# A change to a kernel

A Trainium2 kernel in raw Bass. Each change is traced through the code before it is run; then its result is given, and at the end why.

## The inputs

From the reference program:

~~~python
D_MODEL = 1024
BATCH = 1
SEQ = 256
DEPTH = 2
DH = 64
QBLK = 128
NSA_HEADS = 8
NSA_GROUPS = 2
NSA_R = NSA_HEADS // NSA_GROUPS
L_CMP = 32
D_CMP = 16
CMP_HIDDEN = 128
L_SLC = 64
N_SEL = 8
WINDOW = 512
MLA_HEADS = 4
MLA_NOPE = 64
MLA_ROPE = 32
MLA_V = 64
MLA_Q_LORA = 384
MLA_KV_LORA = 128
ROPE_THETA = 10000.0
FOX_HEADS = 4
XA_HEADS = 4
MEM_LEN = 256
D_FF = 4 * D_MODEL
T5_BUCKETS = 32
T5_MAX_DIST = 128
NSA_W = NSA_HEADS * DH
NSA_KV = NSA_GROUPS * DH
MLA_W = MLA_HEADS * MLA_V
FOX_W = FOX_HEADS * DH
XA_W = XA_HEADS * DH
IN_SIZES = (NSA_W, NSA_KV, NSA_KV, NSA_KV, NSA_KV, NSA_KV, NSA_KV, 3 * NSA_HEADS,
            MLA_Q_LORA, MLA_KV_LORA, MLA_ROPE,
            FOX_W, FOX_W, FOX_W, FOX_HEADS)
N_IN = sum(IN_SIZES)
DN_ALPHA = (2 * DEPTH) ** 0.25
DN_BETA = (8 * DEPTH) ** -0.25
LN_EPS = 1e-5
RMS_EPS = 1e-6
NEG = -1e30
FORCE = 1e4
BRANCH_W = D_MODEL // 2
N_BRANCHES = 3
POOL_WINDOWS = (2, 4, 8, 16)
POOL_GROUPS = 4
RET_HEADS = 4
RET_CHUNK = 128
def setup_inputs(seed=0):
    out = dict(first_inputs(seed))
    for name, value in second_inputs(seed + 1).items():
        if name != "x":
            out[name + "_2"] = value
    return out
def setup_inputs(seed=0):
    import zlib
    import numpy as np
    out = dict(_drawn_inputs(seed))
    spreads = {}
    factors = {'cmp_pe': 6.588,
     'mla_q_norm': 8.0,
     'mla_kv_norm': 8.0,
     'b_ada_2': 4.66,
     'pool_scale_2': 3.999,
     'ret_norm_g_2': 6.827,
     'rwkv_w2_2': 7.319,
     'rwkv_a0_2': 7.826,
     'rwkv_k_k_2': 3.738,
     'rwkv_k_a_2': 3.877,
     'rwkv_ln_w_2': 7.105,
     'rwkv_ln_b_2': 43.423}
    for name, (base, spread) in spreads.items():
        noise = np.random.default_rng([zlib.crc32(name.encode()), seed]).standard_normal(out[name].shape)
        drawn = base * np.exp(spread * noise) if base else spread * noise
        out[name] = __import__('jax').numpy.asarray(drawn.astype(out[name].dtype))
    for name, factor in factors.items():
        out[name] = (out[name] * factor).astype(out[name].dtype)
    return out
~~~

## The kernel

This version passes the check below. Parts that the changes do not touch are left out, as marked.

~~~python
import collections
from contextlib import ExitStack
import numpy as np
import concourse.bass as bass
from concourse import mybir
F32 = mybir.dt.float32
I32 = mybir.dt.int32
F32R = mybir.dt.float32r
ALU = mybir.AluOpType
ACT = mybir.ActivationFunctionType
AX = mybir.AxisListType.X
L = 2
# ... lines 13 to 18 left out
    table, at = {}, 0
# ... lines 20 to 31 left out
C2O, C2N = offsets(C2)
# ... lines 33 to 52 left out
NARROW = {"misc": 512, "rw6": 1024}
FIRST = """misc fq fk fv cq0 cq1 nq0 nq1 kskw vsvw cmpk cmpv g0_0 g0_1 g0_2 g0_3 g1_0 g1_1 g1_2
# ... lines 55 to 57 left out
SECOND = """rw6 rw0 rw1 rw2 rw3 rw4 rw5 rq0 rq1 rk0 rk1 u0 u1 rv0 rv1 rg0 rg1 pg0 pg1
         wg0 wg1 h0_0 h0_1 h0_2 h0_3 h1_0 h1_1 h1_2 h1_3 h2_0 h2_1 h2_2 h2_3 bw0_0 bw0_1 bw1_0 bw1_1
         bw2_0 bw2_1 out0 out1 out2 out3"""
LATER = FIRST.replace("misc fq", "fq misc")
PLAN = [(l, key, NARROW.get(key, PW)) for parts in ((FIRST, LATER), (SECOND, SECOND)) for l in range(L)
        for key in parts[l].split()]
PIECE = {(l, key): n for n, (l, key, width) in enumerate(PLAN)}
WINDOWED = FIRST.split()
POOL_LOW = set(WINDOWED[WINDOWED.index("cq1"):WINDOWED.index("mix2")])
def low_on_pool(n):
# ... lines 68 to 74 stand in the diff
    if key in ("misc", "fq", "fk", "fv", "xq", "xo") or key[0:2] in ("rw", "rq", "rk", "rv", "rg", "pg", "wg") \
            or key in ("u0", "u1"):
        return n + 1
    if key in LAST_PAIR:
        return PIECE[l, LAST_PAIR[key]]
# ... lines 80 to 88 left out
    def now(self):
        return self.sem, self.n
    def mark(self, *name):
        self.table[name if len(name) > 1 else name[0]] = (self.sem, self.n)
# ... lines 93 to 102 left out
    def wait_ge(self, sem, n):
        if self.met.get(id(sem), 0) < n:
            self.met[id(sem)] = n
            self.e.wait_ge(sem, n)
# ... lines 107 to 124 left out
    def take(self, w, *name, keep=False):
        b = self.order.pop(0)
        if not keep:
            self.order.append(b)
        return self.hold(w, b, name)
# ... lines 130 to 147 left out
    def free(self, name, at):
        self.freed.setdefault(name, {})[id(at[0])] = at
def v(ap, **k):
    names = list(k)
    return ap.rearrange("p (" + " ".join(names) + ") -> p " + " ".join(names), **{a: b for a, b in k.items() if b})
def f32(a):
    return a.bitcast(F32)
class Mem:
    def __init__(self, nc, ctx):
        def sb(stack, name, cols):
            return stack.enter_context(nc.sbuf_tensor(name, [128, cols], F32))[:, :]
# ... lines 159 to 164 left out
        self.X = pair(ctx, "X", k=8, n=256)
        self.cg = cg = sb(ctx, "cg", CGN)
        G = lambda n: cg[:, CGO[n][0]:CGO[n][1]]
# ... lines 168 to 171 left out
        self.x3 = v(x, t=2, c=1024)
        self.small = sb(ctx, "small", 160)
# ... lines 174 to 178 left out
        self.cst = v(sb(ctx, "cst", 36 * L), l=L, c=36)
        s1 = ExitStack()
        S = lambda n, c: sb(s1, n, c)
# ... lines 182 to 189 left out
        self.bias = v(S("bias", 2048), h=8, k=256)
        self.rows = rows = S("rows", 2048)
        xh = S("xh", 2048)
        self.xh3 = v(xh, t=2, c=1024)
# ... lines 194 to 244 left out
        S = lambda n, c: sb(s2, n, c)
        self.c2 = c2 = S("c2", C2O["dm"][0])
# ... lines 247 to 250 left out
        self.grow = S("grow", 1024)
        self.mt = S("mt", 1024)
# ... lines 253 to 257 left out
        self.bt = v(S("bt_", 1024), c=4, n=256)
        self.kt = v(S("kt_", 1024), c=4, n=256)
# ... lines 260 to 265 left out
        self.sc2 = S("sc2", 160)
# ... lines 267 to 271 left out
        self.dm = v(late[:, 0:1536], h=4, n=384)
        self.pm0 = v(late[:, 1536:2560], g=4, n=256)
        self.pm1 = v(late[:, 2560:3072], g=4, n=128)
        self.fgr = self.AR.rearrange("p c n a k -> p (c n a k)")[:, 0:1024]
# ... lines 276 to 283 left out
        self.Z = [Zone(Z) for Z in zs]
# ... lines 285 to 288 left out
        self.xs = v(z(10, 4), t=2, c=1024)
        self.turn = [z(n, 1) for n in range(14, 18)]
# ... lines 291 to 337 left out
def jobs2():
    names = [f"{n}{j}" for n in ("rq", "rk", "u", "rv", "rg", "pg", "wg") for j in range(2)]
    first = [[n] for n in names]
# ... lines 341 to 363 left out
class Engines:
    def __init__(self, nc, ctx, A, out):
        sem = lambda n: ctx.enter_context(nc.semaphore(n))
        self.A, self.out = A, out
        self.mem = Mem(nc, ctx)
        self.psum = Psum(ctx.enter_context(nc.psum_tensor("ps", [128, 8, 512], F32)))
# ... lines 370 to 375 left out
        self.at = collections.defaultdict(lambda: (None, 0))
        self.done = collections.defaultdict(lambda: (None, 0))
# ... lines 378 to 382 left out
        self.here = {n: Arrival(s, self.at) for n, s in self.sems.items() if n not in
                     ("tensor", "vector", "scalar", "gpsimd")}
    def raw(self, n):
# ... lines 386 to 388 left out
def tensor_program(w, K):
    e, M, P, ps, at, done = w.e, K.mem, K.tensor, K.psum, K.at, K.done
    ident, ui, X = M.ident, M.ui, M.X
# ... lines 392 to 397 left out
    def turn(o, a):
        return e.transpose(o, a, ident[0:a.shape[0], 0:a.shape[0]])
# ... lines 400 to 403 left out
    def gemmT(l, name, key, xT, x_at, widths=(128, 128), nk=8, k0=0, ncol=256, col0=0, frees=True):
# ... lines 405 to 431 left out
    def gemmN(l, name, key, xT, x_at, ncol=256):
# ... lines 433 to 443 left out
    def wide(l, name, key, j, xT, x_at, first=True, last=True, tiles=(0, 1)):
        kh, ch = j // 2, j % 2
# ... lines 446 to 460 left out
    def wide_all(l, name, keys, xT, x_at, first=True, last=True):
# ... lines 462 to 467 left out
    def turn_x(src, name, *x_at):
        for i in range(2):
            for c in range(0, 8, 2):
                t = ps[(*name, c // 2)] if i else ps.take(w, *name, c // 2, keep=True)
                w.wait_ge(*at[x_at[c // 4][i]])
                for m in range(2):
                    last = turn(t[:, (m * 2 + i) * 128:(m * 2 + i + 1) * 128], src[:, i, (c + m) * 128:(c + m + 1) * 128])
                if i:
                    last.then_inc(*P(*name, c // 2))
                    ps.give(*name, c // 2)
# ... lines 478 to 509 left out
        nt, S = key_tiles(u), M.Sr[slot(l, u)]
# ... lines 511 to 726 left out
        for ch in range(2):
# ... lines 728 to 776 left out
    def job2(l, name):
        if name[0] == "h":
            gemm_half(l, name[0:4], name[0:4], int(name[5]), X, ("X", "h", l))
        elif name == "pr":
            P.mark("X read", l)
        elif name[0:2] == "bw":
            bq, hf, m = int(name[2]), int(name[4]), int(name[6])
            gemmT(l, ("bw", bq, 2 * hf + m), name[0:5], X, ("PR", l), nk=4, k0=4 * bq, ncol=512, col0=256 * m, frees=m == 1)
        elif name[0:2] in ("rg", "pg", "wg"):
            gemmT(l, name, name, X, ("X", "h", l))
        else:
            gemmN(l, name, name, X, ("X", "h", l))
    def retention_scores(l, h):
        Z = M.Z[l]
        t = ps.take(w, "ST", h, l)
        for i in range(2):
            w.wait_ge(*at["qT", i, l])
            w.wait_ge(*at["kT", i, l])
        mm(t[:, 0:256], Z.kTr[:, h, 0:128], Z.qTr[:, h, :], True, True)
# ... lines 796 to 802 stand in the diff
        jobs.fill()
        w2a2 = M.v2b[:, 512:1024]
        w.wait_ge(*at["v2b", l])
# ... lines 806 to 819 left out
        for c in range(4):
            last = mm(t[0:8, 0:256], M.hsel[:, c, :], M.kt[:, c, :], c == 0, c == 3)
# ... lines 822 to 945 left out
        Z = M.Z[l]
# ... lines 947 to 953 left out
        Z = M.Z[l]
# ... lines 955 to 1053 left out
def vector_program(w, K):
    e, M, V, ps, at, done = w.e, K.mem, K.vector, K.psum, K.at, K.done
    X, x3, xh3, small, ui = M.X, M.x3, M.xh3, M.small, M.ui
# ... lines 1057 to 1059 left out
    def split_to(n, half=1):
        while state["split"] <= min(2 * n + half, 2 * len(PLAN) - 1):
            m, h = divmod(state["split"], 2)
            state["split"] += 1
            if not low_on_pool(m):
                raw, (hi, lo), c = K.raw(m), K.part(m), PLAN[m][2] // 2
                w.wait_ge(*at["hi", m, h])
                e.tensor_tensor(lo[:, h * c:h * c + c], raw[:, h * c:h * c + c], f32(hi[:, h * c:h * c + c]),
                                ALU.subtract).then_inc(*V("low", m, h))
    def use(l, key):
        split_to(ahead(PIECE[l, key]))
    def use_half(l, name):
        key, m = name.split(".")
        split_to(PIECE[l, key] + 1 + int(m))
    def bank(*name):
        w.wait_ge(*done[name if len(name) > 1 else name[0]])
        return ps[name]
    def low(raw, hl, *name):
        return e.tensor_tensor(hl[1], raw, f32(hl[0]), ALU.subtract).then_inc(*V(*name))
# ... lines 1079 to 1081 left out
    def residual(l, name, i, ch):
        o, t = x3[:, i, ch * 512:(ch + 1) * 512], bank(name, i, ch, l)
        e.scalar_tensor_tensor(out=o, in0=o, scalar=ALPHA, in1=t[:, :], op0=ALU.mult, op1=ALU.add).then_inc(*V())
        ps.free((name, i, ch, l), V.now())
        w.wait_ge(*V.now())
        stats(i, ch)
    def stats(i, ch):
        q = 64 + 24 * i + 6 * ch
        e.bn_stats(small[:, q:q + 6], x3[:, i, ch * 512:(ch + 1) * 512]).then_inc(*V())
    def variance(l, n, i):
        s, name = small, f"ln{n}"
        w.wait_ge(*V.now())
        e.bn_aggr(s[:, 24 + 2 * i:26 + 2 * i], s[:, 64 + 24 * i:76 + 24 * i]).then_inc(*V())
        w.wait_ge(*V.now())
        e.tensor_scalar(s[:, 28 + i:29 + i], s[:, 25 + 2 * i:26 + 2 * i], 1e-5, None, ALU.add).then_inc(*V("var", name, i, l))
# ... lines 1097 to 1109 left out
    def add_and_norm(l, name, n, following):
        for i in range(2):
            for ch in range(2):
                residual(l, name, i, ch)
                if i and ch == 0:
                    normalize(l, n, 0)
                    split_to(following, 0)
            variance(l, n, i)
        normalize(l, n, 1)
        split_to(following)
# ... lines 1120 to 1126 left out
    def turned(src, dst, g, b, raws):
        for c in range(0, 8, 2):
            raw = v(raws[c // 2], c=2, n=256)
            if c % 4 == 0:
                t = bank(*src, c // 2)
                for m in range(2):
                    e.tensor_scalar(raw[:, m, :], t[:, m * 256:(m + 1) * 256], g[:, c + m:c + m + 1],
                                    b[:, c + m:c + m + 1], ALU.mult, ALU.add).then_inc(*V("Xraw", *dst, c // 2))
                ps.free((*src, c // 2), V.now())
        for c in range(0, 8, 2):
            raw = v(raws[c // 2], c=2, n=256)
            w.wait_ge(*at[("Xhi",) + dst + (c // 2,)])
            low(raw, [h[:, c:c + 2, :] for h in X], *dst, c // 2)
# ... lines 1140 to 1169 left out
    def soften(l, u):
# ... lines 1171 to 1179 left out
        S = M.Sr[slot(l, u)][:, :, 0:nk]
        scale = float(96 ** -0.5) if u[0] == "m" else 0.125
# ... lines 1182 to 1185 left out
        e.tensor_reduce(column(M.nmv, u), S, AX, ALU.max, negate=True).then_inc(*V("max", u, l))
# ... lines 1187 to 1257 left out
    def cmp_hidden(l, s_):
        t = bank(f"h{s_}", l)
        ga, gb, bias = M.hs[:, 320:350], M.hs[:, 352:382], M.hs[:, 350:351]
# ... lines 1261 to 1305 left out
                e.tensor_copy(M.bias[:, 2 * i:2 * i + 2, :], bank("bias", i)[:, :]).then_inc(*V("bias", i))
# ... lines 1307 to 1381 left out
        e.tensor_tensor(v(M.xtmp, h=8, d=64), v(t[:, :], h=8, d=64), ri.unsqueeze(2).to_broadcast([128, 8, 64]),
                        ALU.mult).then_inc(*V())
# ... lines 1384 to 1407 left out
    def mixer(l):
# ... lines 1409 to 1429 left out
        for bq in (2, 1, 0):
            for j in range(4):
# ... lines 1432 to 1442 left out
                else:
                    tmp = M.Pr[k % 2]
# ... lines 1445 to 1484 left out
        for ch in range(2):
# ... lines 1486 to 1496 left out
    def angles():
        small_, cs, tmp = small, M.cs, M.Pr[0]
# ... lines 1499 to 1525 left out
    def small_constants(l):
# ... lines 1527 to 1536 left out
        e.tensor_scalar(c[:, 32:36], second_vectors(l, "ka"), -1.0, 1.0, ALU.mult, ALU.add).then_inc(*V("cst", l))
# ... lines 1538 to 1544 left out
    def modulation(l, t):
        o = M.ada[t % ADA_SLOTS]
        w.wait_ge(*at["ada", l, t])
        e.scalar_tensor_tensor(out=o, in0=o, scalar=0.5, in1=M.crow, op0=ALU.mult, op1=ALU.mult,
                               accum_out=M.adac[:, 24 * l + t:24 * l + t + 1]).then_inc(*V("ada sum", l, t))
    def mlp(l):
        for g in range(4):
            for j in range(4 * g, 4 * g + 4):
                use(l, f"up{j}")
                raw = M.raws[j % 2]
                hv = v(raw, c=2, n=256)
# ... lines 1556 to 1558 left out
                low(hv, [h[:, 2 * (j % 4):2 * (j % 4) + 2, :] for h in M.A1], "h", l, g, j % 4)
# ... lines 1560 to 1563 left out
            for j in range(4):
                use(l, f"dn{j}_{g}")
                if g < 3:
                    modulation(l, 8 * g + 4 + j)
                elif j == 0:
                    small_constants(l)
# ... lines 1570 to 1587 stand in the diff
    for l in range(L):
        mixer(l)
        cross(l)
        mlp(l)
    V.mark("v", "first block")
    sc2 = M.sc2
    def begins(what, l):
# ... lines 1595 to 1615 stand in the diff
        elif name == "pr":
            for n, src, k in (("P", M.sgP, 0), ("R", M.sgR, 4)):
                w.wait_ge(*at["PRhi", n, l])
                e.tensor_tensor(X[1][:, k:k + 4, :], src, f32(X[0][:, k:k + 4, :]), ALU.subtract).then_inc(
# ... lines 1620 to 1624 left out
        elif name[0:2] in ("rg", "pg", "wg"):
            use(l, name)
# ... lines 1627 to 1649 left out
    def headnorm(banks, name, n, d, eps, dsts):
        nh = n * len(banks)
        st, mv = sc2[:, 48:48 + 6 * nh], sc2[:, 100:100 + 2 * nh]
# ... lines 1653 to 1659 left out
        for h in range(nh):
            e.bn_aggr(mv[:, 2 * h:2 * h + 2], st[:, 6 * h:6 * h + 6]).then_inc(*V())
        w.wait_ge(*V.now())
        e.tensor_scalar(va, mv2[:, :, 1], eps, None, ALU.add).then_inc(*V("hvar", *name))
        for b, dst in zip(banks, dsts):
            k = n * banks.index(b)
            e.tensor_tensor(dst, v(ps[b][:, 0:n * d], h=n, d=d), mv2[:, k:k + n, 0].unsqueeze(2).to_broadcast([128, n, d]),
                            ALU.subtract).then_inc(*V())
# ... lines 1668 to 1672 left out
                last.then_inc(*V())
            last = e.tensor_tensor(dst, dst, rv[:, k * n:k * n + n].unsqueeze(2).to_broadcast([128, n, d]), ALU.mult)
        return last
# ... lines 1676 to 1691 stand in the diff
        prev = 0
        for j in (6, 0, 1, 2, 3, 4, 5):
            nch = 2 if j < 6 else 1
            use(l, f"rw{j}")
            dst = (M.r4, M.k4, M.v4)[j // 2][:, 2 * (j % 2):2 * (j % 2) + 2, :] if j < 6 else Z.wa.unsqueeze(1)
            w.wait_ge(*at["praw", j, l])
            e.tensor_tensor(dst, Z.praw[:, 0:nch, 0:256], Z.praw[:, 0:nch, 1:257], ALU.subtract).then_inc(*V())
# ... lines 1699 to 1706 left out
        lw, cu, aa, r4, k4, v4, ee, bt, kt = M.lw, M.cu, M.aa, M.r4, M.k4, M.v4, Z.ee, M.bt, M.kt
        e.tensor_scalar(lw, lw, -0.5 * EH, -0.5 * EH, ALU.mult, ALU.add).then_inc(*V())
        w.wait_ge(*V.now())
        for c in range(4):
            for i in range(2):
                n_ = slice(i * 128, (i + 1) * 128)
                e.tensor_tensor_scan(cu[:, c, n_], ui[:, 128:256], lw[:, c, n_], 0.0, ALU.mult, ALU.add).then_inc(*V())
# ... lines 1714 to 1717 left out
        e.tensor_tensor(sS, cu8[:, :, 0, 127], cu8[:, :, 0, 63], ALU.subtract).then_inc(*V())
# ... lines 1719 to 1723 left out
        e.tensor_tensor(cu_f, cu_f, mid.unsqueeze(2).to_broadcast([128, 8, 128]), ALU.subtract).then_inc(*V("cm", l))
# ... lines 1725 to 1820 left out
    def turn_y(l, i):
        n_ = slice(i * 128, (i + 1) * 128)
# ... lines 1823 to 1830 left out
    def rwkv_low(l, i):
        n_ = slice(i * 128, (i + 1) * 128)
# ... lines 1833 to 1839 left out
    def chunk(l, i, jobs):
        Z = M.Z[l]
# ... lines 1842 to 1902 left out
        if i == 0:
            w.wait_ge(*at["sS", l])
            for q in range(2):
                t = bank("S1", q, l)
                e.tensor_tensor(M.S1[:, 2 * q:2 * q + 2, :], v(t[:, 0:128], c=2, d=64),
                                sc2[:, 36 + 2 * q:38 + 2 * q].unsqueeze(2).to_broadcast([128, 2, 64]), ALU.mult).then_inc(*V("S1", l))
                ps.free(("S1", q, l), V.now())
        w.wait_ge(*done["chunk", i, l])
# ... lines 1911 to 1919 stand in the diff
        for i in range(2):
            chunk(l, i, jobs)
        turn_y(l, 1)
# ... lines 1923 to 1925 left out
        V.mark("A2", l, 1)
        jobs.rest()
        for j in range(4):
# ... lines 1929 to 1955 stand in the diff
    state = {"split": 0}
    def act(o, a, f, **k):
        return e.activation(o, a, f, **k)
    def copy(o, a):
        return e.activation(o, a, ACT.Copy)
    def split_to(n):
        while state["split"] <= min(n, len(PLAN) - 1):
            m = state["split"]
            state["split"] += 1
            raw, hi, c = K.raw(m), K.part(m)[0], PLAN[m][2] // 2
            w.wait_ge(*at["piece", m])
            if m >= SPLIT:
                w.wait_ge(*done["piece", m - SPLIT])
            for h in range(2):
                copy(hi[:, h * c:h * c + c], raw[:, h * c:h * c + c]).then_inc(*S("hi", m, h))
    def use(l, key):
        split_to(ahead(PIECE[l, key]))
    def use_half(l, name):
        key, m = name.split(".")
        split_to(PIECE[l, key] + 1 + int(m))
    def bank(*name):
        w.wait_ge(*done[name if len(name) > 1 else name[0]])
        return ps[name]
    def copy_out(l, name, dst, src):
        copy(dst, src).then_inc(*S(name, l))
        ps.free((name, l), S.now())
    def layernorm(l, n):
        name = f"ln{n}"
        if n == 0:
            w.wait_ge(*done["OT", 3, l])
        else:
            w.wait_ge(*done["T", f"ln{n - 1}", l, 3])
            w.wait_ge(*at["x", f"ln{n - 1}", l])
        for i, h in ((0, 0), (0, 1), (1, 1)):
            c = slice(512 * h, 512 * h + 512)
            w.wait_ge(*at["shift", name, i, l])
            act(xh3[:, i, c], x3[:, i, c], ACT.Identity, scale=small[:, 30 + i:31 + i], bias=small[:, i:i + 1]).then_inc(
                *S("xh", i, h, name, l))
    def turned(src, dst, g, b, raws):
        def take(c):
            t = bank(*src, c // 2)
            raw = v(raws[c // 2], c=2, n=256)
            for m in range(2):
                act(raw[:, m, :], t[:, m * 256:(m + 1) * 256], ACT.Identity, scale=g[:, c + m:c + m + 1],
                    bias=b[:, c + m:c + m + 1]).then_inc(*S())
            ps.free((*src, c // 2), S.now())
        def high(c):
            if c % 4:
                w.wait_ge(*S.now())
            else:
                w.wait_ge(*at[("Xraw",) + dst + (c // 2,)])
            copy(X[0][:, c:c + 2, :], v(raws[c // 2], c=2, n=256)).then_inc(*S(*(("Xhi",) + dst + (c // 2,))))
        take(2)
        high(0)
        high(2)
        take(6)
        high(4)
        high(6)
# ... lines 2014 to 2055 left out
        act(az, az, ACT.Exp, scale=-1.0).then_inc(*S())
        w.wait_ge(*at["cg"])
        w.wait_ge(*S.now())
        act(az, az, ACT.Ln, bias=M.one).then_inc(*S("softplus", l))
        w.wait_ge(*at["misc", l])
        act(M.gt, M.misc[:, :, 32:56], ACT.Tanh, scale=0.5).then_inc(*S("tanh gt", l))
    def mla_norm(l):
# ... lines 2063 to 2065 left out
        for i in range(2):
            for m, (a, b, n) in enumerate(spans):
                act(M.xtmp[:, a:b], M.cq[:, i, a:b], ACT.Square, scale=float(n ** -0.5),
                    accum_out=small[:, 32 + 2 * i + m:33 + 2 * i + m]).then_inc(*S("sumsq", l))
# ... lines 2070 to 2152 left out
    def cross(l):
# ... lines 2154 to 2158 left out
        act(M.xq, v(bank("xq", l)[:, :], c=2, n=256), ACT.Copy, scale=0.125).then_inc(*S("xq", l))
# ... lines 2160 to 2171 left out
    def turned_cross(l, i):
        copy(M.A1[0][:, 0:2, i * 128:(i + 1) * 128], v(bank("xOT", i, l)[:, 0:256], c=2, n=128)).then_inc(*S("xOThi", i, l))
    def mlp(l):
        for g in range(4):
            for j in range(4 * g, 4 * g + 4):
                use(l, f"up{j}")
# ... lines 2178 to 2182 left out
                if j == 0:
                    w.wait_ge(*at["c", l])
                    for h in range(2):
                        act(M.Sr[h].rearrange("p j k -> p (j k)"), M.crow[:, 512 * h:512 * h + 512], ACT.Tanh,
                            scale=0.5).then_inc(*S("tanh c", l))
                ps.free((("up", j), l), S.now())
                w.wait_ge(*at["square", j, l])
                copy(M.A1[0][:, 2 * (j % 4):2 * (j % 4) + 2, :], hv).then_inc(*S("hhi", j, l))
            for j in range(4):
                use(l, f"dn{j}_{g}")
                if (l, g, j) == (0, 1, 0):
                    w.wait_ge(*at["angles"])
# ... lines 2195 to 2210 stand in the diff
    for l in range(L):
        mixer(l)
        cross(l)
        mlp(l)
    S.mark("s", "first block")
    def begins(what, l):
        w.wait_ge(*done[what, l])
        for q in "vg":
            w.wait_ge(*at[q, what, l])
    def job2(l, name):
        if name[0] == "h":
            use_half(l, name)
            if name[5] == "1":
                b, j, key = int(name[1]), int(name[3]), name[0:4]
                t = bank(key, l)
                begins("ph3", l)
                act(M.gates2[:, b, 2 * j:2 * j + 2, :], v(t[:, :], c=2, n=256), ACT.Tanh, scale=0.5).then_inc(*S("gates2", l))
                ps.free((key, l), S.now())
        elif name == "pr":
            w.wait_ge(*done["X read", l])
            w.wait_ge(*at["oP", l])
            copy(X[0][:, 0:4, :], M.sgP).then_inc(*S("PRhi", "P", l))
            w.wait_ge(*at["oR", l])
            copy(X[0][:, 4:8, :], M.sgR).then_inc(*S("PRhi", "R", l))
        elif name[0:2] == "bw":
            use_half(l, name)
        elif name[0:2] in ("rg", "pg", "wg"):
            use(l, name)
# ... lines 2239 to 2241 left out
            act(o, v(t[:, :], c=2, n=256), ACT.Tanh, scale=0.5).then_inc(*S("silu", name, l))
        else:
            use(l, name)
            Z, j = M.Z[l], int(name[-1])
            dst = {"rq": Z.rq3, "rk": Z.rk3, "u": Z.u3, "rv": Z.rv3}[name[:-1]]
            copy_out(l, name, dst[:, :, j * 256:(j + 1) * 256], v(bank(name, l)[:, :], t=2, c=256))
# ... lines 2248 to 2262 stand in the diff
            use(l, f"rw{j}")
            t = bank(("rw", j), l)
            w.wait_ge(*at[mixed])
            copy(Z.praw[:, 0:nch, 1:257], v(t[:, :], c=2, n=256)[:, 0:nch, :]).then_inc(*S("praw", j, l))
# ... lines 2267 to 2271 left out
        for cp in range(2):
            for n, dst, hb in (("lw", M.lw, c_[:, 24:28]), ("aa", M.aa, c_[:, 28:32])):
                t = bank(n, cp, l)
                for m in range(2):
                    c = 2 * cp + m
                    act(dst[:, c, :], t[:, m * 256:(m + 1) * 256], ACT.Tanh, scale=0.5, bias=hb[:, c:c + 1]).then_inc(
# ... lines 2278 to 2288 left out
        act(M.kt, M.bt, ACT.Square).then_inc(*S("kk2", l))
        jobs.fill()
        w.wait_ge(*at["n8 in", l])
        act(Z.n8, Z.n8, ACT.Sqrt).then_inc(*S("n8 root", l))
# ... lines 2293 to 2297 left out
        act(ee, M.cu, ACT.Exp, scale=-1.0).then_inc(*S("e-", l))
# ... lines 2299 to 2317 left out
        for hf in range(2):
            copy(M.grow[:, hf * 512:(hf + 1) * 512], bank("grow", hf, l)[:, :]).then_inc(*S("grow", l))
# ... lines 2320 to 2325 left out
    def rwkv_high(l, i):
        n_ = slice(i * 128, (i + 1) * 128)
        w.wait_ge(*at["oW", i, l])
        copy(M.A2[l][0][:, :, n_], M.sgW[:, :, n_]).then_inc(*S("A2hi", i, l))
    for l in range(L):
# ... lines 2331 to 2333 left out
        for i in range(2):
            for n in range(SLOTS):
                jobs.fill()
                if (i, n) == (0, 3):
                    w.wait_ge(*at["gated", l])
                    for c in range(4):
                        act(M.sgW[:, c, :], M.sgW[:, c, :], ACT.Copy, scale=M.v2[:, lnw + c:lnw + c + 1]).then_inc(*S("scaled", l))
# ... lines 2341 to 2345 left out
        for hf in range(2):
            use(l, f"bw2_{hf}")
            for j in (2 * hf, 2 * hf + 1):
                w.wait_ge(*at["merged2", 2, j, l])
                w.wait_ge(*done["PR read", l])
# ... lines 2351 to 2356 stand in the diff
    state = {"split": 0}
    def split_to(n):
        while state["split"] <= min(n, len(PLAN) - 1):
            m = state["split"]
            state["split"] += 1
            if low_on_pool(m):
                raw, (hi, lo), c = K.raw(m), K.part(m), PLAN[m][2] // 2
                for h in range(2):
                    w.wait_ge(*at["hi", m, h])
                    for a in range(h * c, h * c + c, 512):
                        o = slice(a, min(a + 512, h * c + c))
                        e.tensor_tensor(lo[:, o], raw[:, o], f32(hi[:, o]), ALU.subtract).then_inc(*G("low", m, h))
    def use(l, key):
        split_to(ahead(PIECE[l, key]))
    def use_half(l, name):
        key, m = name.split(".")
        split_to(PIECE[l, key] + 1 + int(m))
    def root(o, a, n):
        return e.tensor_tensor(o, a, M.negh.to_broadcast([128, n]), ALU.pow)
    def load_rows(l, n):
        e.dma_start(M.rows.rearrange("p (a c) -> p a c", a=2), A["lnrow"][l, n].partition_broadcast(128)).then_inc(
            *here["rows"]("rows", n, l))
    def job1(l, name):
        key = PROJ_T.get(name) or PROJ_N.get(name) or name
        if "." in name:
            use_half(l, name)
        elif (l, key) in PIECE:
            use(l, key)
    def layernorm(l, n):
        for i in range(2):
            w.wait_ge(*at["var", f"ln{n}", i, l])
            root(small[:, 30 + i:31 + i], small[:, 28 + i:29 + i], 1).then_inc(*G("rstd", f"ln{n}", i, l))
    def norm_rows(l, n):
        w.wait_ge(*((at["low", PIECE[l, "xo"], 1], at["ada sum", l, ADA - 1])[n] if n < 2 else at["low", PIECE[l + 1, "fv"], 1]))
        w.wait_ge(*at["rows", n, l])
# ... lines 2392 to 2402 left out
    def mixer(l):
# ... lines 2404 to 2416 left out
        if l == 0:
            w.wait_ge(*at["table"])
            e.dma_start(K.scr, M.hid[0:8, 1024:1536]).then_inc(*here["scr"]("scr"))
# ... lines 2420 to 2422 left out
            e.dma_start(M.toep, src).then_inc(*here["toep"]("toep"))
# ... lines 2424 to 2427 left out
        root(small[:, 36:40], small[:, 36:40], 4).then_inc(*G("crstd", l))
# ... lines 2429 to 2431 left out
        for b in (3, 2, 0, 1):
            use(l, f"br{b}")
        w.wait_ge(*at["merged", l])
        load_rows(l, 0)
        for j in range(4):
            use(l, f"mix{j}")
    e.dma_start(M.v1, A["v1"]).then_inc(*here["v1"]("v1"))
    w.wait_ge(*at["cg"])
    for l in range(L):
        mixer(l)
        layernorm(l, 0)
# ... lines 2443 to 2456 stand in the diff
        for q in "vs":
            w.wait_ge(*at[q, what, l])
    def rotate(l):
        Z = M.Z[l]
        a, b = (v(M.grow[:, 512 * k:512 * k + 512], h=4, s=2, d=64) for k in range(2))
        w.wait_ge(*at["cs"])
        for src, n in ((Z.rq3, "rq"), (Z.rk3, "rk")):
            w.wait_ge(*at[n + "0", l])
            w.wait_ge(*at[n + "1", l])
            for i in range(2):
# ... lines 2467 to 2474 left out
                e.tensor_tensor(s4[:, :, 0, :], a[:, :, 0, :], b[:, :, 1, :], ALU.subtract).then_inc(*G())
                e.tensor_tensor(s4[:, :, 1, :], b[:, :, 0, :], a[:, :, 1, :], ALU.add).then_inc(*G("rot", l))
    def job2(l, name):
        if "." in name:
            use_half(l, name)
        elif name != "pr":
            use(l, name)
        if name == "rk1":
            rotate(l)
# ... lines 2484 to 2501 stand in the diff
        w.wait_ge(*at["tanh aa", 1, l])
        e.tensor_scalar(M.aa, M.aa, 0.5, 0.5, ALU.mult, ALU.add).then_inc(*G("aa", l))
        for _ in range(5):
            jobs.fill()
        w.wait_ge(*at["bt a", l])
        c_, ka = M.cst[:, l, 32:36], V2N * l + V2O["ka"][0]
        for c in range(4):
            e.tensor_scalar(M.aa[:, c, :], M.aa[:, c, :], M.v2[:, ka + c:ka + c + 1], c_[:, c:c + 1], ALU.mult,
# ... lines 2510 to 2517 left out
        w.wait_ge(*done["turned", l])
        e.memset(Z.gb_flat, 0.0).then_inc(*G())
        unit = M.unit.unsqueeze(1).to_broadcast([128, 8, 64])
        w.wait_ge(*at["c2"])
# ... lines 2522 to 2524 left out
        w.wait_ge(*done["scored", l])
# ... lines 2526 to 2533 left out
        begins("ph3", l)
# ... lines 2535 to 2538 left out
            headnorm(8, "y", i, l)
            jobs.fill()
        G.mark("g", "end2", l)
# ... lines 2542 to 2551 stand in the diff
    def load_to(n):
        while state["piece"] <= min(n, len(PLAN) - 1):
            m = state["piece"]
            state["piece"] += 1
            if m >= RAW:
                w.wait_ge(*at["low", m - RAW, 1])
            l, key, width = PLAN[m]
            e.dma_start(K.raw(m), A["w"][PK[l, key], :, 0:width]).then_inc(*here[f"piece{m % RAW}"]("piece", m))
    def load(name, dst, src, *step):
        e.dma_start(dst, src).then_inc(*here[name](*(step or (name,))))
    def load_ada(l, t):
        load(f"ada{t % ADA_SLOTS}", M.ada[t % ADA_SLOTS], A["ada"][l, t], "ada", l, t)
    load("xT0", M.xTr[:, 0:4, :], A["xT"][:, 0:4, :])
    load_to(0)
    load("xT1", M.xTr[:, 4:8, :], A["xT"][:, 4:8, :])
    load_to(2)
    load("cg", M.cg, A["cg"])
    load("v2", M.v2, A["v2"])
# ... lines 2570 to 2573 left out
    for l in range(L):
        load_to(PIECE[l, "fv"] + 2)
        if l == 0:
            w.wait_ge(*at["X", "in", 3])
        else:
            w.wait_ge(*done["piece", PIECE[l - 1, "dn3_3"]])
# ... lines 2580 to 2616 left out
def build(nc, A, out):
    with ExitStack() as ctx:
        K = Engines(nc, ctx, A, out)
        for program in (tensor_program, vector_program, scalar_program, gpsimd_program, sync_program):
            program(Port(Count()), K)
        K.at, K.done = ({k: a for k, a in t.items() if a[0] is not None} for t in (K.at, K.done))
        K.restart()
        block = ctx.enter_context(nc.Block())
# ... lines 2625 to 2639 left out
def constants():
    f = np.float32
    P = 128
# ... lines 2643 to 2683 left out
    c2 = np.zeros((P, C2N), f)
# ... lines 2685 to 2687 left out
    both = lambda a: np.concatenate([a, a], 0)
# ... lines 2689 to 2698 left out
    dm = np.zeros((P, 4, 384), f)
# ... lines 2700 to 2710 left out
        M = ((j[:, None] <= i[None, :]) & (j[:, None] > i[None, :] - w)) / np.minimum(i + 1, w)[None, :] \
# ... lines 2712 to 2718 left out
def host_layout(I):
    cg, c1, c2, oh = constants()
# ... lines 2721 to 2729 left out
    nq, nkc, nvc, nks, nvs, nkw, nvw, ng, cq, ckv, kr, fq, fk, fv, ff = [slice(o[i], o[i + 1]) for i in range(15)]
# ... lines 2731 to 2736 left out
    for l in range(L):
# ... lines 2738 to 2742 left out
        for key, c in (("cmpk", wi[:, nkc]), ("cmpv", wi[:, nvc])):
# ... lines 2744 to 2758 left out
        for j in range(4):
            r_, c_ = slice(512 * (j // 2), 512 * (j // 2) + 512), slice(512 * (j % 2), 512 * (j % 2) + 512)
# ... lines 2761 to 2771 left out
        for n, key in enumerate(("u", "pg", "rq", "rk", "rv", "rg")):
# ... lines 2773 to 2800 left out
        for n, key in (("w0", "rwkv_w0_2"), ("a0", "rwkv_a0_2"), ("kk", "rwkv_k_k_2"), ("ka", "rwkv_k_a_2"),
                       ("lnw", "rwkv_ln_w_2"), ("lnb", "rwkv_ln_b_2")):
# ... lines 2803 to 2808 left out
    C = np.ascontiguousarray
    return dict(w=W, uq=uq, w1=w1, ada=ada, cg=cg, c1=c1, c2=c2, oh=oh, v1=C(v1.reshape(128, -1)), v2=C(v2.reshape(128, -1)), v2b=v2b, x=C(nat(I["x"])), xT=C(trn(I["x"])),
                memT=C(trn(I["mem"])), lnrow=C(np.stack([I["ln_g"], I["ln_b"]], axis=2)), c=C(I["c_2"][0]),
                pos=C(I["positions_2"][0].reshape(2, 128).T),
                fg=C(I["final_g_2"]))
def kernel(**inputs):
# ... lines 2815 to 2819 left out
    A = {}
    for k, a in arrays.items():
        A[k] = nc.dram_tensor(f"in_{k}", a.shape, _mybir.dt.from_np(a.dtype), kind="ExternalInput").ap()
# ... lines 2823 to 2827 left out
~~~

## The check

Each version is built for the chip and then run in the instruction-level simulator with its race detector on. The run must end, and the outputs must be finite and agree with the reference within bounds. A version can fail by a data race, a semaphore race, a deadlock, NaN or inf, wrong values, a read of memory that it has not written, or a refusal by the build. The simulator fills memory that was never written with NaN and refuses most reads of bytes that still belong to an earlier tile.

## Change 1, to the kernel above

~~~diff
--- before.py
+++ after.py
@@ -68,7 +68,7 @@
     l, key, width = PLAN[n]
     if key in WINDOWED:
         return key in POOL_LOW
-    return key[0] in "hbo" and key != "h0_0" or key == "rw0" or (key, l) == ("rw6", 1)
+    return key[0] in "hb" and key != "h0_0" or key in ("rw6", "rw0")
 LAST_PAIR = {"mix2": "mix3", "mix3": "mix3", "dn2_3": "dn3_3", "dn3_3": "dn3_3", "out2": "out3", "out3": "out3"}
 def ahead(n):
     l, key, width = PLAN[n]
@@ -796,7 +796,13 @@
         mm(t[:, 256:384], Z.kTr[:, h, 128:256], Z.qTr[:, h, 128:256], True, True).then_inc(*P("ST", h, l))
     def prepare(l, jobs):
         Z = M.Z[l]
-        turn_x(Z.xs, ("T", "h", l), *[[("xs", 0, h, l), ("xs", 1, h, l)] for h in range(2)])
+        for i in range(2):
+            for q in range(2):
+                t = ps.take(w, "T", "h", l, i, q)
+                w.wait_ge(*at["xs", i, q, l])
+                for m in range(4):
+                    last = turn(t[:, m * 128:(m + 1) * 128], Z.xs[:, i, (4 * q + m) * 128:(4 * q + m + 1) * 128])
+                last.then_inc(*P("T", "h", l, i, q))
         for j in (6, 0, 1, 2, 3, 4, 5):
             nch = 2 if j < 6 else 1
             gemmT(l, ("rw", j), f"rw{j}", X, ("X", "h", l), widths=(128,) * nch, ncol=128 * nch)
@@ -1570,18 +1576,65 @@
                 if (l, g, j) == (0, 1, 0):
                     angles()
         w.wait_ge(*at["x", "ln1", l])
-        add_and_norm(l, "dn", 2, PIECE[(l + 1, "fq") if l < L - 1 else (0, "rw6")])
         if l < L - 1:
+            add_and_norm(l, "dn", 2, PIECE[l + 1, "fq"])
             norm_turned(l, 2)
             return
+        for ch in range(2):
+            residual(l, "dn", 0, ch)
+        last_norm(l, 0)
+        residual(l, "dn", 1, 0)
+        sum_squares(0, 0)
+        scale_rows(0, 0)
+        residual(l, "dn", 1, 1)
+        last_norm(l, 1)
+        enter(0)
+    def last_norm(l, i):
+        variance(l, 2, i)
         w.wait_ge(*at["rows", 2, l])
-        for i, h in ((1, 0), (1, 1), (0, 1)):
+        begun = []
+        for h in range(2):
             c = slice(512 * h, 512 * h + 512)
-            w.wait_ge(*at["xh", i, h, "ln2", l])
-            e.tensor_tensor(x3[:, i, c], xh3[:, i, c], M.rows[:, c], ALU.mult).then_inc(*V())
-            w.wait_ge(*V.now())
-            e.tensor_tensor(x3[:, i, c], x3[:, i, c], M.rows[:, 1024 + 512 * h:1536 + 512 * h],
-                            ALU.add).then_inc(*V("x", i, h, "fast"))
+            e.scalar_tensor_tensor(out=x3[:, i, c], in0=x3[:, i, c], scalar=small[:, 24 + 2 * i:25 + 2 * i], in1=M.rows[:, c],
+                                   op0=ALU.subtract, op1=ALU.mult).then_inc(*V())
+            begun.append(V.now())
+        w.wait_ge(*at["rstd", "ln2", i, l])
+        for h in range(2):
+            c = slice(512 * h, 512 * h + 512)
+            w.wait_ge(*begun[h])
+            e.scalar_tensor_tensor(out=x3[:, i, c], in0=x3[:, i, c], scalar=small[:, 30 + i:31 + i],
+                                   in1=M.rows[:, 1024 + 512 * h:1536 + 512 * h], op0=ALU.mult, op1=ALU.add).then_inc(
+                *V("x done", i, h, 0))
+    def sum_squares(b, i):
+        w.wait_ge(*at["squares", i, b])
+        q = small[:, 36 + 2 * i:38 + 2 * i]
+        e.scalar_tensor_tensor(out=M.sc2[:, 2 + i:3 + i], in0=q[:, 0:1], scalar=1e-6, in1=q[:, 1:2], op0=ALU.add,
+                               op1=ALU.add).then_inc(*V("rvar", i, b))
+    def scale_rows(b, i):
+        w.wait_ge(*at["rrstd", i, b])
+        e.tensor_scalar(M.Z[b].xs[:, i, 0:512], x3[:, i, 0:512], M.sc2[:, 4 + i:5 + i], None, ALU.mult).then_inc(
+            *V("xs", i, 0, b))
+    def modulate(b, i):
+        c_ = M.cst[:, b, :]
+        t, raw = bank("T", "h", b, i, 0), v(M.Z[b].turn[2 * i], c=4, n=128)
+        for c in range(4):
+            e.tensor_scalar(raw[:, c, :], t[:, c * 128:(c + 1) * 128], c_[:, 8 + c:9 + c], c_[:, c:c + 1], ALU.mult,
+                            ALU.add).then_inc(*V("Xraw", "h", b, i, 0))
+        ps.free(("T", "h", b, i, 0), V.now())
+    def low_of(b, i, q):
+        n_ = slice(i * 128, (i + 1) * 128)
+        w.wait_ge(*at["Xhi", "h", b, i, q])
+        low(v(M.Z[b].turn[2 * i + q], c=4, n=128), [h[:, 4 * q:4 * q + 4, n_] for h in X], "X", "h", b, 2 * q)
+        V.mark("X", "h", b, 2 * q + 1)
+    def enter(b):
+        modulate(b, 0)
+        sum_squares(b, 1)
+        low_of(b, 0, 0)
+        scale_rows(b, 1)
+        low_of(b, 0, 1)
+        modulate(b, 1)
+        for q in range(2):
+            low_of(b, 1, q)
     for j in range(4):
         w.wait_ge(*at["Xhi", "in", j])
         low(M.xTr[:, 2 * j:2 * j + 2, :], [h[:, 2 * j:2 * j + 2, :] for h in X], "X", "in", j)
@@ -1595,21 +1648,6 @@
         w.wait_ge(*done[what, l])
         for q in "sg":
             w.wait_ge(*at[q, what, l])
-    def rms(first):
-        if first:
-            q4 = v(small[:, 36:40], i=2, h=2)
-            w.wait_ge(*at["squares"])
-            e.tensor_tensor(sc2[:, 2:4], q4[:, :, 0], q4[:, :, 1], ALU.add).then_inc(*V())
-            w.wait_ge(*V.now())
-            return e.tensor_scalar(sc2[:, 2:4], sc2[:, 2:4], 1e-6, None, ALU.add)
-        w.wait_ge(*V.now())
-        for i in range(2):
-            e.bn_aggr(small[:, 24 + 2 * i:26 + 2 * i], small[:, 64 + 24 * i:76 + 24 * i]).then_inc(*V())
-        mv = v(small[:, 24:28], i=2, a=2)
-        w.wait_ge(*V.now())
-        e.tensor_tensor(sc2[:, 2:4], mv[:, :, 0], mv[:, :, 0], ALU.mult).then_inc(*V())
-        w.wait_ge(*V.now())
-        return e.scalar_tensor_tensor(out=sc2[:, 2:4], in0=sc2[:, 2:4], scalar=1e-6, in1=mv[:, :, 1], op0=ALU.add, op1=ALU.add)
     def job2(l, name):
         if name[0] == "h":
             use_half(l, name)
@@ -1676,16 +1714,10 @@
     def prepare(l, jobs):
         Z = M.Z[l]
         V.mark("v", "begin", l)
-        rms(l == 0).then_inc(*V("rvar", l))
-        w.wait_ge(*at["rrstd", l])
-        if l:
-            begins("begin", l)
-        for h in range(2):
-            c = slice(512 * h, 512 * h + 512)
-            e.tensor_scalar(Z.xs[:, 0, c], x3[:, 0, c], sc2[:, 4:5], None, ALU.mult).then_inc(*V("xs", 0, h, l))
-        split_to(PIECE[l, "rw0"])
-        c_ = M.cst[:, l, :]
-        turned(("T", "h", l), ("X", "h", l), c_[:, 8:16], c_[:, 0:8], Z.turn)
+        if l == 0:
+            w.wait_ge(*done["first block"])
+            for q in "sg":
+                w.wait_ge(*at[q, "first block"])
         w.wait_ge(*V.now())
         e.memset(Z.praw[:, :, 0:1], 0.0).then_inc(*V("mixed", -1, l))
         begins("begin", l)
@@ -1911,9 +1943,19 @@
         headnorm([("y", q, i, l) for q in range(2)], ("y", i, l), 4, 64, 64e-5,
                  [v((M.bN, M.kN)[i][:, 256 * q:256 * q + 256], h=4, d=64) for q in range(2)]).then_inc(*V("yW", i, l))
         jobs.fill()
-    w.wait_ge(*done["first block"])
-    for q in "sg":
-        w.wait_ge(*at[q, "first block"])
+    def combine(l, i, ch):
+        t, tmp = bank("out", i, ch, l), (M.bt, M.kt)[ch].rearrange("p c n -> p (c n)")[:, 512 * i:512 * i + 512]
+        w.wait_ge(*at["grow", l])
+        e.tensor_tensor(tmp, t[:, :], M.grow[:, ch * 512:(ch + 1) * 512], ALU.mult).then_inc(*V())
+        ps.free(("out", i, ch, l), V.now())
+        o = x3[:, i, ch * 512:(ch + 1) * 512]
+        w.wait_ge(*V.now())
+        e.tensor_tensor(o, o, tmp, ALU.add).then_inc(*V("x done", i, ch, l + 1))
+    def finish(i):
+        w.wait_ge(*at["rrstd", i, L])
+        w.wait_ge(*at["fg"])
+        e.scalar_tensor_tensor(out=x3[:, i, :], in0=x3[:, i, :], scalar=sc2[:, 4 + i:5 + i], in1=M.fgr, op0=ALU.mult,
+                               op1=ALU.mult).then_inc(*V("out", i))
     for l in range(L):
         jobs = Jobs(jobs2(), lambda name: job2(l, name))
         prepare(l, jobs)
@@ -1929,27 +1971,21 @@
             if j % 2 == 0:
                 use(l, f"bw2_{j // 2}")
             merge(l, 2, j)
-        otmp = [t.rearrange("p c n -> p (c n)") for t in (M.bt, M.kt)]
         for j in range(4):
             use(l, f"out{j}")
-        for i in range(2):
-            for ch in range(2):
-                t = bank("out", i, ch, l)
-                tmp = otmp[ch][:, 512 * i:512 * i + 512]
-                w.wait_ge(*at["grow", l])
-                e.tensor_tensor(tmp, t[:, :], M.grow[:, ch * 512:(ch + 1) * 512], ALU.mult).then_inc(*V())
-                ps.free(("out", i, ch, l), V.now())
-                o = x3[:, i, ch * 512:(ch + 1) * 512]
-                w.wait_ge(*V.now())
-                e.tensor_tensor(o, o, tmp, ALU.add).then_inc(*V())
-                w.wait_ge(*V.now())
-                stats(i, ch)
-    rms(False).then_inc(*V("rvar", L))
-    w.wait_ge(*at["rrstd", L])
-    w.wait_ge(*at["fg"])
-    for i in range(2):
-        e.scalar_tensor_tensor(out=x3[:, i, :], in0=x3[:, i, :], scalar=sc2[:, 4 + i:5 + i], in1=M.fgr, op0=ALU.mult,
-                               op1=ALU.mult).then_inc(*V("out", i))
+        for ch in range(2):
+            combine(l, 0, ch)
+        sum_squares(l + 1, 0)
+        if l < L - 1:
+            scale_rows(l + 1, 0)
+        combine(l, 1, 0)
+        if l == L - 1:
+            finish(0)
+        combine(l, 1, 1)
+        if l < L - 1:
+            enter(l + 1)
+    sum_squares(L, 1)
+    finish(1)
 def scalar_program(w, K):
     e, M, S, ps, at, done = w.e, K.mem, K.scalar, K.psum, K.at, K.done
     X, x3, xh3, small = M.X, M.x3, M.xh3, M.small
@@ -2195,16 +2231,44 @@
                     act(M.cs[:, 1], v(M.Pr[0][:, 0:128], t=2, d=64), ACT.Sin).then_inc(*S())
                     w.wait_ge(*at["turned angles"])
                     act(M.cs[:, 0], v(M.Pr[0][:, 128:256], t=2, d=64), ACT.Sin).then_inc(*S("cs"))
-        split_to(PIECE[(l + 1, "fq") if l < L - 1 else (0, "rw6")])
-        layernorm(l, 2)
         if l < L - 1:
+            split_to(PIECE[l + 1, "fq"])
+            layernorm(l, 2)
             norm_turned(l, 2)
-            return
-        for i, h in ((1, 0), (1, 1), (0, 1), (0, 0)):
+    def squares(b, i):
+        for h in range(2):
             c = slice(512 * h, 512 * h + 512)
-            w.wait_ge(*at["x", i, h, "fast"])
-            act(xh3[:, i, c], x3[:, i, c], ACT.Square, scale=1 / 32,
-                accum_out=small[:, 36 + 2 * i + h:37 + 2 * i + h]).then_inc(*S("squares"))
+            w.wait_ge(*at["x done", i, h, b])
+            act(M.mt[:, c] if b else xh3[:, i, c], x3[:, i, c], ACT.Square, scale=1 / 32,
+                accum_out=small[:, 36 + 2 * i + h:37 + 2 * i + h]).then_inc(*S("squares", i, b))
+    def scale_rows(b, i):
+        w.wait_ge(*at["rrstd", i, b])
+        act(M.Z[b].xs[:, i, 512:1024], x3[:, i, 512:1024], ACT.Copy, scale=M.sc2[:, 4 + i:5 + i]).then_inc(*S("xs", i, 1, b))
+    def modulate(b, i):
+        c_ = M.cst[:, b, :]
+        w.wait_ge(*at["cst", b])
+        t, raw = bank("T", "h", b, i, 1), v(M.Z[b].turn[2 * i + 1], c=4, n=128)
+        for c in range(4):
+            act(raw[:, c, :], t[:, c * 128:(c + 1) * 128], ACT.Identity, scale=c_[:, 12 + c:13 + c],
+                bias=c_[:, 4 + c:5 + c]).then_inc(*S("Xraw", "h", b, i, 1))
+        ps.free(("T", "h", b, i, 1), S.now())
+    def high_of(b, i, q):
+        w.wait_ge(*(at["Xraw", "h", b, i, q]))
+        copy(X[0][:, 4 * q:4 * q + 4, i * 128:(i + 1) * 128], v(M.Z[b].turn[2 * i + q], c=4, n=128)).then_inc(
+            *S("Xhi", "h", b, i, q))
+    def enter(b):
+        split_to(PIECE[b, "rw6"])
+        squares(b, 0)
+        scale_rows(b, 0)
+        split_to(PIECE[b, "rw0"])
+        modulate(b, 0)
+        squares(b, 1)
+        high_of(b, 0, 0)
+        scale_rows(b, 1)
+        high_of(b, 0, 1)
+        modulate(b, 1)
+        for q in range(2):
+            high_of(b, 1, q)
     for j in range(4):
         w.wait_ge(*at[f"xT{j // 2}"])
         copy(X[0][:, 2 * j:2 * j + 2, :], M.xTr[:, 2 * j:2 * j + 2, :]).then_inc(*S("Xhi", "in", j))
@@ -2248,15 +2312,9 @@
     def prepare(l, jobs):
         Z = M.Z[l]
         S.mark("s", "begin", l)
-        w.wait_ge(*at["rrstd", l])
+        enter(l)
+        c_ = M.cst[:, l, :]
         begins("begin", l)
-        for h in range(2):
-            c = slice(512 * h, 512 * h + 512)
-            act(Z.xs[:, 1, c], x3[:, 1, c], ACT.Copy, scale=M.sc2[:, 5:6]).then_inc(*S("xs", 1, h, l))
-        split_to(PIECE[l, "rw0"])
-        c_ = M.cst[:, l, :]
-        w.wait_ge(*at["cst", l])
-        turned(("T", "h", l), ("X", "h", l), c_[:, 8:16], c_[:, 0:8], Z.turn)
         mixed = ("mixed", -1, l)
         for j in (6, 0, 1, 2, 3, 4, 5):
             nch = 2 if j < 6 else 1
@@ -2351,6 +2409,8 @@
                 copy(X[0][:, 2 * j:2 * j + 2, :], v(M.mgx[j], c=2, n=256)).then_inc(*S("mghi2", l, j))
         for j in range(4):
             use(l, f"out{j}")
+    for i in range(2):
+        squares(L, i)
 def gpsimd_program(w, K):
     e, M, G, ps, at, done, A, here = w.e, K.mem, K.gpsimd, K.psum, K.at, K.done, K.A, K.here
     x3, xh3, small, sc2 = M.x3, M.xh3, M.small, M.sc2
@@ -2443,14 +2503,15 @@
         norm_rows(l, 0)
         layernorm(l, 1)
         norm_rows(l, 1)
-        layernorm(l, 2)
         if l < L - 1:
+            layernorm(l, 2)
             norm_rows(l, 2)
-    w.wait_ge(*at["rows", 2, L - 1])
-    w.wait_ge(*at["xh", 0, 0, "ln2", L - 1])
-    e.tensor_tensor(x3[:, 0, 0:512], xh3[:, 0, 0:512], M.rows[:, 0:512], ALU.mult).then_inc(*G())
-    w.wait_ge(*G.now())
-    e.tensor_tensor(x3[:, 0, 0:512], x3[:, 0, 0:512], M.rows[:, 1024:1536], ALU.add).then_inc(*G("x", 0, 0, "fast"))
+    def row_scale(b, i):
+        w.wait_ge(*at["rvar", i, b])
+        root(M.sc2[:, 4 + i:5 + i], M.sc2[:, 2 + i:3 + i], 1).then_inc(*G("rrstd", i, b))
+    def last_scale(i):
+        w.wait_ge(*at["var", "ln2", i, L - 1])
+        root(small[:, 30 + i:31 + i], small[:, 28 + i:29 + i], 1).then_inc(*G("rstd", "ln2", i, L - 1))
     G.mark("g", "first block")
     def begins(what, l):
         w.wait_ge(*done[what, l])
@@ -2484,18 +2545,24 @@
     def headnorm(nh, *name):
         w.wait_ge(*at["hvar", *name])
         root(sc2[:, 130:130 + nh], sc2[:, 120:120 + nh], nh).then_inc(*G("hrstd", *name))
-    w.wait_ge(*done["first block"])
-    for q in "vs":
-        w.wait_ge(*at[q, "first block"])
-    e.dma_start(M.c2, A["c2"][:, 0:C2O["dm"][0]]).then_inc(*here["c2"]("c2"))
     for l in range(L):
         Z = M.Z[l]
         jobs = Jobs(jobs2(), lambda name: job2(l, name))
         G.mark("g", "begin", l)
-        w.wait_ge(*at["rvar", l])
-        root(sc2[:, 4:6], sc2[:, 2:4], 2).then_inc(*G("rrstd", l))
+        if l == 0:
+            last_scale(0)
+        row_scale(l, 0)
+        split_to(PIECE[l, "rw6"])
+        if l == 0:
+            last_scale(1)
+        row_scale(l, 1)
         split_to(PIECE[l, "rw0"])
         begins("begin", l)
+        if l == 0:
+            w.wait_ge(*done["first block"])
+            for q in "vs":
+                w.wait_ge(*at[q, "first block"])
+            e.dma_start(M.c2, A["c2"][:, 0:C2O["dm"][0]]).then_inc(*here["c2"]("c2"))
         e.dma_start(M.v2b, A["v2b"][l]).then_inc(*here["v2b"]("v2b", l))
         jobs.fill()
         jobs.fill()
@@ -2542,10 +2609,8 @@
         jobs.rest()
         for hf in range(2):
             use(l, f"bw2_{hf}")
-        for j in range(4):
-            use(l, f"out{j}")
-    w.wait_ge(*at["rvar", L])
-    root(sc2[:, 4:6], sc2[:, 2:4], 2).then_inc(*G("rrstd", L))
+    for i in range(2):
+        row_scale(L, i)
 def sync_program(w, K):
     e, M, at, done, A, here = w.e, K.mem, K.at, K.done, K.A, K.here
     state = {"piece": 0}
~~~

### Trace

1. Hunks in order.
 - `low_on_pool`: the `out*` pieces go from Pool to Vector, and `rw6` of layer 0 goes from Vector to Pool.
 - Tensor `prepare`: `turn_x` becomes four transposes groups, one PSUM bank per (i, q), named `("T","h",l,i,q)`.
 - Vector `mlp`: the last layer gets `last_norm`, `sum_squares`, `scale_rows`, `modulate`, `low_of`, `enter`. They touch `x3`, `rows`, `small[24:40]`, `sc2[2:6]`, `Z.xs`, `Z.turn` and `X`.
 - Vector `rms` is removed, and the "first block" waits move into `prepare`. The tail becomes `combine` and `finish`.
 - Scalar: `squares` (scratch `xh3` or `mt`), `scale_rows`, `modulate`, `high_of`, `enter`.
 - Pool: `last_scale`, `row_scale`, the `c2` load after `begins`, and the `out` uses removed.

2. Names. Tensor reads `at["xs", i, q, l]`. Vector marks `("xs", i, 0, b)` and Scalar marks `("xs", i, 1, b)`; q=0 reads columns 0:512 and q=1 reads 512:1024, so each half has its own writer. The banks are freed as `("T","h",b,i,0)` by Vector and `(...,1)` by Scalar, the same tuple as `take`. One engine reads each bank, which also avoids the collision that the Trainium skill describes for two engines in one bank and quadrant.

3. Does `gemmT` still find `("X","h",l)`? `low_of` marks `2*q` by the increment and `2*q+1` by `V.mark`. For i=0, then i=1, the later mark replaces the earlier, so each of j=0..3 ends at the i=1 value, which covers both row halves. The high part is covered because `low_of` waits `at["Xhi","h",b,i,q]`.

4. Deadlock at the first entry (b=0). Vector: residual (0,0),(0,1), `variance` marks `var ln2 0`, then waits `rstd`. Pool: `last_scale(0)` supplies it, then `row_scale(0,0)` waits `rvar`. Vector marks `x done 0 h 0`, residual (1,0), and `sum_squares(0,0)` waits Scalar's squares; Scalar's `enter(0)` first splits `rw6`, then does those squares. `rvar` frees Pool's `rrstd`. Pool then splits `rw6`, whose `hi` Scalar has already issued, and waits `var ln2 1`. Vector does `scale_rows`, residual (1,1), `last_norm(1)`. No cycle.

5. The middle of `enter(0)`. Vector `modulate(0,0)` needs T(0,0), fed by its own xs. Scalar `modulate(0,0)` needs T(0,1), fed by its own xs. Scalar then does `squares(0,1)`; Vector waits it in `sum_squares(0,1)`, marks `rvar`, and Pool roots. Scalar `high_of(0,0,0)` needs Vector's Xraw, already issued. Vector `low_of(0,0,0)` needs that copy. Both then scale row tile 1, Tensor transposes T(1,0),T(1,1), and the rest follows. This order closes too. Whether Tensor waits on the vector's "first block" mark before `prepare` lies in left-out lines.

6. At b=1: `combine(0,0)`, `combine(0,1)`, sum, scale, `combine(1,0)`, `combine(1,1)`, `enter(1)`. Scalar reaches `enter(1)` after `use out3`. Pool goes to `row_scale(1,0)`, splits `rw6`, then `row_scale(1,1)`; nothing there waits for a later item. At b=2, `finish(0)` waits `rrstd 0 L`, which Pool issues after `squares(L,0)` and `rvar`. It precedes `combine(1,1)`, and Pool's second root only follows. No cycle.

7. Is `X` overwritten while `out` matmuls of layer 0 read it? `high_of` waits Xraw, which waits T(b,i,q). These transposes come after the `out` matmuls on Tensor, and the Trainium skill says matmuls start and complete in program order. That closes the write-after-read.

8. Scratch. `squares(1,0)` and `squares(1,1)` share `mt[:, c]`. The second waits `x done 1`, from `combine(1,·)`, issued after Vector waited `squares 0`. At b=0, `xh3` has separate rows per i, and its ln1 readers precede `at["x","ln1",l]`, which Vector waits before the residuals.

9. Scalars. `small[36+2i:38+2i]` is read after `at["squares", i, b]`; the last increment (h=1) is the marked one. `sc2[4+i]` is rewritten for b+1 only after `rvar` of b+1, which follows Scalar's later squares and Vector's own reads. These orders close through the chain.

10. Values. `last_norm` gives (x−mean)·g, then ·rstd + b: the old layernorm reordered. Its second pass waits `begun[h]`. The variance scalar is read after `V.now()` in `variance`. Squares at scale 1/32 sum to the mean over 1024 columns; adding 1e-6 agrees with the old mean²+var+1e-6. `modulate` takes gains `8+c` and `12+c`, shifts `c` and `4+c`, as `c_[:, 8:16]`, `c_[:, 0:8]` did. `turn[2*i+q]` is used consistently for c=4, n=128: 512 columns.

11. Removed barrier. Before the "first block" waits, code now writes `sc2[2:6]`, `Z[0].xs` and `Z[0].turn`, all second-phase memory. `turn` is written only after T, when Tensor's first-block matmuls have completed. `xs` row 0 is written after dn bank (1,0), while dn (1,1), `rows`, `xh3`, `x3` are still live. Whether `xs` or `sc2` shares bytes with those lies in the left-out allocation. `c2` is still held behind the waits, and `squares(0,·)` avoids `mt`.

12. Scalar's and Pool's "first block" marks now precede their `xh3` and `sc2` work. Can a later DMA overwrite `xh3` too soon? Vector's own mark comes after `enter(0)`, whose last `low_of` waits Scalar's last Xhi; Pool's c2 load follows `row_scale(0,1)`, after both squares. Anyone waiting on all three marks is covered.

13. Splits. `rw6` and `rw0` are both Pool's for both layers, and Pool calls `split_to` for each, so dropping Vector's split loses nothing. Vector still calls `use(l, f"out{j}")`, so it now makes those lows. The `low` mark releases Sync's reload whichever engine made it.

14. Operands. Vector takes one PSUM input at most, Pool's roots stay in SBUF, and the `[P,1]` scalars are fp32. Nothing here is illegal.

15. No fault follows from the printed lines. The riskiest access is the early `Z[0].xs`/`sc2` write, whose overlay is not printed; a race there would be the first failure. For `X` and `turn`, the wait on `done["T","h",…]` closes the hazard. The forecast is a pass.

Verdict before the run: it passes the check (chance of passing: 72 in 100).

### Result

The version passed the check. It also gave the right result on a Trainium2 chip.

## Why change 1 passed

A near version failed with a data race:

~~~text
PsumBankConflict: PSUM bank conflict (core 0): DVE READ(ps) and the earlier Activation READ(ps) both use PSUM bank 3, partitions 0-31, and nothing orders them: the earlier instruction is Activation instruction #636 and engine DVE is only synchronized with Activation instructions through #631.
Prior Instruction I-17354 : ACT Activation out=[dt.float32@Z0_set+7552:[[9216, 128], [1, 128]]] in=[dt.float32@ps_set+1920:[[4096, 128], [1, 128]], dt.float32@cst_set+3:[[72, 128], [1, 1]], dt.float32@cst_set+11:[[72, 128], [1, 1]], 0] func=ActivationFunctionType.Identity  update:S[scalar_done]++1
[cut]
~~~

From that version to this one:

~~~diff
--- before.py
+++ after.py
@@ -1617,11 +1617,9 @@
     def modulate(b, i):
         c_ = M.cst[:, b, :]
-        for q in range(2):
-            t, raw = bank("T", "h", b, i, q), v(M.Z[b].turn[2 * i + q], c=4, n=128)
-            for m in range(2):
-                c = 4 * q + m
-                e.tensor_scalar(raw[:, m, :], t[:, m * 128:(m + 1) * 128], c_[:, 8 + c:9 + c], c_[:, c:c + 1], ALU.mult,
-                                ALU.add).then_inc(*V("Xraw", "h", b, i, q))
-            ps.free(("T", "h", b, i, q), V.now())
+        t, raw = bank("T", "h", b, i, 0), v(M.Z[b].turn[2 * i], c=4, n=128)
+        for c in range(4):
+            e.tensor_scalar(raw[:, c, :], t[:, c * 128:(c + 1) * 128], c_[:, 8 + c:9 + c], c_[:, c:c + 1], ALU.mult,
+                            ALU.add).then_inc(*V("Xraw", "h", b, i, 0))
+        ps.free(("T", "h", b, i, 0), V.now())
     def low_of(b, i, q):
         n_ = slice(i * 128, (i + 1) * 128)
@@ -2250,14 +2248,11 @@
         c_ = M.cst[:, b, :]
         w.wait_ge(*at["cst", b])
-        for q in range(2):
-            t, raw = bank("T", "h", b, i, q), v(M.Z[b].turn[2 * i + q], c=4, n=128)
-            for m in (2, 3):
-                c = 4 * q + m
-                act(raw[:, m, :], t[:, m * 128:(m + 1) * 128], ACT.Identity, scale=c_[:, 8 + c:9 + c],
-                    bias=c_[:, c:c + 1]).then_inc(*S())
-            ps.free(("T", "h", b, i, q), S.now())
+        t, raw = bank("T", "h", b, i, 1), v(M.Z[b].turn[2 * i + 1], c=4, n=128)
+        for c in range(4):
+            act(raw[:, c, :], t[:, c * 128:(c + 1) * 128], ACT.Identity, scale=c_[:, 12 + c:13 + c],
+                bias=c_[:, 4 + c:5 + c]).then_inc(*S("Xraw", "h", b, i, 1))
+        ps.free(("T", "h", b, i, 1), S.now())
     def high_of(b, i, q):
-        w.wait_ge(*S.now())
-        w.wait_ge(*at["Xraw", "h", b, i, q])
+        w.wait_ge(*(at["Xraw", "h", b, i, q]))
         copy(X[0][:, 4 * q:4 * q + 4, i * 128:(i + 1) * 128], v(M.Z[b].turn[2 * i + q], c=4, n=128)).then_inc(
             *S("Xhi", "h", b, i, q))
~~~

The fragile place is `modulate`, where Vector and Scalar evacuate the transposes at the same time. It holds because each engine takes a whole bank: Vector `bank("T", "h", b, i, 0)`, Scalar `bank("T", "h", b, i, 1)`. Tensor takes a separate bank per (i, q) with `ps.take(w, "T", "h", l, i, q)`, and the engine that reads a bank also frees it.

In the near version both engines looped `for q in range(2)`; Vector read blocks m = 0, 1 and Scalar m = 2, 3 of the same bank. The message fits: `ps_set+1920` is bank 3, column 384, so m = 3; `cst_set+3` and `cst_set+11` give c = 3, so q = 0; `Z0_set+7552` is 384 past 14 × 512 = 7168, the turn tile of i = 0. The Vector instruction is not named in the part shown; likely it is `modulate(0, 0)` reading the same bank. Vector knew Scalar only through #631, and the read was #636.

The deciding rule is in the message and in the Trainium skill's PSUM page: two engines must not use one bank and quadrant at once, reads against reads and disjoint columns included. The near version on a chip: not run.

The trace in hindsight. Step 2 decided it: "One engine reads each bank", with the collision rule named, is what the near version broke. Steps 5, 7, 8 and 11 lean partly on left-out lines: Tensor's waits before `prepare`, its `out` matmuls, the earlier readers of `xh3`, and the memory overlay. Step 15 put the greatest risk on the early `Z[0].xs` and `sc2` writes; the pass with the race detector on shows no race there in this run. The correct result on the chip covers the values.

To carry over. When the evacuation of matmul or transpose output is split between Vector and Scalar, check that the split falls between PSUM banks (or quadrants), since unordered reads of disjoint columns in one bank and quadrant still conflict.
